# A change to a kernel

A Trainium2 kernel in raw Bass. Each change is traced through the code before it is run; then its result is given, and at the end why.

## The inputs

From the reference program:

~~~python
D_MODEL = 1024
BATCH = 1
SEQ = 512
DEPTH = 2
DEC_BATCH = 8
DEC_SEQ = 1
PAST_LEN = 2048
PAGE_SIZE = 128
N_EVEN = (DEPTH + 1) // 2
N_ODD = DEPTH // 2
D_FF = ((8 * D_MODEL // 3 + 127) // 128) * 128
RMS_EPS = 1e-6
ROPE_THETA = 10000.0
CHUNK = 128
Q_BLOCK = 128
RET_HEADS = 4
RET_DK = D_MODEL // 8
RET_DV = D_MODEL // 4
SSM_HEADS = 16
SSM_HEAD_DIM = 64
SSM_D_INNER = SSM_HEADS * SSM_HEAD_DIM
SSM_STATE = 64
SSM_GROUPS = 2
CONV_W = 4
CONV_DIM = SSM_D_INNER + 2 * SSM_GROUPS * SSM_STATE
HYB_IN = 2 * RET_HEADS * RET_DK + 2 * RET_HEADS * RET_DV + SSM_D_INNER + CONV_DIM + SSM_HEADS
HYB_MIX = RET_HEADS * RET_DV + SSM_D_INNER
MLA_HEADS = 16
Q_LORA = 512
KV_LORA = 256
QK_NOPE = 64
QK_ROPE = 32
V_DIM = 64
MLA_IN = Q_LORA + KV_LORA + QK_ROPE
MLA_SCALE = (QK_NOPE + QK_ROPE) ** -0.5
kernel_name = 'hybrid_retention_ssd_mla_macaron_step'
~~~

The reference program's inputs, by name, type and shape:

~~~text
x_prompt: float32 [1, 512, 1024]
x_sample: float32 [8, 1, 1024]
state_ret: float32 [1, 8, 4, 128, 256]
state_ssm: float32 [1, 8, 16, 64, 64]
state_conv: float32 [1, 8, 3, 1280]
cache_ckv: float32 [1, 160, 128, 256]
cache_krope: float32 [1, 160, 128, 32]
page_table: int32 [8, 16]
norm_ffn1: float32 [2, 1024]
ffn1_w_in: float32 [2, 1024, 5632]
ffn1_w_out: float32 [2, 2816, 1024]
norm_mix: float32 [2, 1024]
norm_ffn2: float32 [2, 1024]
ffn2_w_in: float32 [2, 1024, 5632]
ffn2_w_out: float32 [2, 2816, 1024]
hyb_w_in: float32 [1, 1024, 5392]
hyb_w_out: float32 [1, 2048, 1024]
hyb_conv_w: float32 [1, 4, 1280]
hyb_conv_b: float32 [1, 1280]
hyb_dt_bias: float32 [1, 16]
hyb_a_log: float32 [1, 16]
hyb_d_skip: float32 [1, 16]
hyb_norm_w: float32 [1, 1024]
mla_w_in: float32 [1, 1024, 800]
mla_q_norm_w: float32 [1, 512]
mla_kv_norm_w: float32 [1, 256]
mla_w_uq: float32 [1, 512, 1536]
mla_w_uk: float32 [1, 256, 16, 64]
mla_w_uv: float32 [1, 256, 16, 64]
mla_w_o: float32 [1, 1024, 1024]
final_norm_w: float32 [1024]
~~~

## The kernel

This version passes the check below. Parts that the changes do not touch are left out, as marked.

~~~python
import numpy as np
import concourse.bass as bass
from concourse import mybir
from contextlib import ExitStack
F32 = mybir.dt.float32
F32R = mybir.dt.float32r
I32 = mybir.dt.int32
ALU = mybir.AluOpType
ACT = mybir.ActivationFunctionType
AX = mybir.AxisListType
P = 128
D = 1024
KD = D // P
NP_ = 512
NS = 8
T = NP_ + NS
TH = T // 2
TQ = T // 4
NTT = NP_ // P
FF = 2816
KF = FF // P
EPS = 1e-6
# ... lines 23 to 26 left out
SH, SHD = 16, 64
CONV_W = 4
XBC = 10
MH, NOPE, ROPE, VD = 16, 64, 32, 64
QL, KVL = 512, 256
MLA_SCALE = (NOPE + ROPE) ** -0.5
NEG = -1e30
R = 4
CW = 4 * P
BLOB = 2 * KVL + ROPE
V_FFN1, V_MIX, V_FFN2 = (0, 24), (8, 32), (16, 40)
V_FINAL, V_CONVW, V_CONVB, V_DSKIP, V_HNORM, V_QNORM, V_KVNORM, V_DTB, V_ALOG, V_KEND = 48, 56, 96, 106, 114, 122, 126, 128, 144, 160
V_SEL = 176
V_COLS = 180
# ... lines 41 to 50 left out
    def step(self, name, chunks=0, unused=0):
# ... lines 52 to 94 left out
    for g, after in enumerate(("ssm xT0", "ssm xT1", "ssm prep")):
# ... lines 96 to 160 left out
def program(nc, io, phases=PHASES):
# ... lines 162 to 165 left out
    def at(name, shape, offset, dtype=F32):
        return nc.alloc_sbuf_tensor_at(name, shape, dtype, offset=offset)
# ... lines 168 to 171 left out
    XT, _ = sb("residual", [P, KD, T])
    XH, XH_OFF = sb("x_high", [P, KD, T], F32R)
    XL, XL_OFF = sb("x_low", [P, KD, T], F32R)
    WRAW, _ = sb("w_raw", [P, R, CW])
    WH, WH_OFF = sb("w_high", [P, R, CW], F32R)
    WL, _ = sb("w_low", [P, R, CW], F32R)
    RSTD, RSTD_OFF = sb("rstd", [P, T])
    SQS, SQS_OFF = sb("square_sums", [P, T])
    cursor[0] += 4 * T
    SQT, SQT_OFF = sb("squares", [P, 2, T])
# ... lines 182 to 185 left out
    PV, _ = sb("vectors", [P, V_COLS])
    CON, _ = sb("constants", [P, 5, P])
    REGION = cursor[0]
    IDENT, ONES, UPTO, AFTER, NEGM = (CON[:, i, :] for i in range(5))
# ... lines 190 to 193 left out
    PS = nc.alloc_psum_tensor("psum", [P, 8, 512], F32)
    stack = ExitStack()
    sem = lambda name: stack.enter_context(nc.semaphore(name))
# ... lines 197 to 216 left out
    def bank0(step):
        return 4 * plan.set_of[step]
    def acc(step, banks=4):
        return PS[:, bank0(step):bank0(step) + banks, 0:TH]
    def halves(ap):
        return ap.rearrange("p (b t) -> p b t", b=2)
    def wait_full(eng, step, i=None):
        n = plan.turn_of[step] + 1
        eng.wait_ge(acc_full[plan.set_of[step]], n if i is None else n + i)
    def wait_free(eng, step, i=None):
        n = plan.turn_of[step] + 1
        eng.wait_ge(acc_free[plan.set_of[step]], n if i is None else n + i)
    def acquire(pe, step, i=None):
# ... lines 230 to 245 left out
        step, last, real = plan.chunks[n - R]
# ... lines 247 to 253 left out
    def split_high(act, n, i=None, used=0, split=0, per_slot=0):
# ... lines 255 to 258 left out
        nc.scalar.activation(WH[:, slot, :], WRAW[:, slot, :], ACT.Copy).then_inc(w_high, 1)
# ... lines 260 to 264 left out
    def gemm(pe, step, mtiles, ktiles, rhs, i=None, split=0, before_k=None, cols=TH):
# ... lines 266 to 320 left out
    e.AFTER, e.GU, e.GU_OFF, e.IDENT, e.NEGM, e.ONES = AFTER, GU, GU_OFF, IDENT, NEGM, ONES
    e.PS, e.PV, e.REGION, e.RSTD, e.SQS_OFF, e.RSTD_OFF = PS, PV, REGION, RSTD, SQS_OFF, RSTD_OFF
    e.SQT_OFF, e.UPTO, e.VT_OFF, e.WH, e.WH_OFF, e.WL = SQT_OFF, UPTO, VT_OFF, WH, WH_OFF, WL
    e.XH, e.XH_OFF, e.XL, e.acc, e.acc_free = XH, XH_OFF, XL, acc, acc_free
    e.acc_full, e.acquire, e.at, e.bank0, e.first_wait = acc_full, acquire, at, bank0, first_wait
    e.gemm, e.halves, e.io, e.nc, e.nn_of = gemm, halves, io, nc, nn_of
    e.out_stored, e.pe_stats, e.phases, e.plan, e.sem = out_stored, pe_stats, phases, plan, sem
# ... lines 328 to 333 left out
    def _(sp):
# ... lines 335 to 355 left out
        for pair in range(1, 4):
            tiles = slice(2 * pair, 2 * pair + 2)
            sp.dma_start(XT[:, tiles, :], io["x"][:, tiles, :]).then_inc(x_loaded[pair], 16)
# ... lines 359 to 370 left out
    def _(pe):
        def ffn(f):
            nn = nn_of[f]
            gemm(pe, (f, "in", 0), 2, KD, x_rhs, before_k=first_wait(pe, nn))
# ... lines 375 to 381 left out
            for g in (0, 1):
                gemm(pe, (f, "out", g), 2, KF, h_rhs,
                     before_k=(lambda k: pe.wait_ge(hl_done, done - KF + k + 1)) if g == 0 else None)
# ... lines 385 to 401 left out
    def _(act):
        ahead = [0]
        def splits(k):
            for _ in range(k):
                split_high(act, ahead[0])
                ahead[0] += 1
# ... lines 408 to 423 left out
        def highs(nn, pair, tiles=range(2)):
            for m in tiles:
                t = 2 * pair + m
                nc.scalar.activation(XH[:, t, :], XT[:, t, :], ACT.Copy,
                                     scale=PV[:, norm_col[nn] + t:norm_col[nn] + t + 1]).then_inc(xh_done, 1)
        def roots(nn):
            act.wait_ge(rcp_done, nn + 1)
            nc.scalar.activation(VT[:, 2, :], VT[:, 1, :], ACT.Sqrt).then_inc(root_done, 1)
        def stats(step, nn):
# ... lines 433 to 435 left out
            nc.scalar.activation(RSTD[:].rearrange("p (q t) -> p q t", q=4), PS[:, b0:b0 + 4, TH:TH + TQ],
                                 ACT.Copy).then_inc(rstd_done, 1)
# ... lines 438 to 440 left out
        def hidden_high(f, g, i=None):
# ... lines 442 to 445 left out
            nc.scalar.activation(out, src, ACT.Copy).then_inc(hh_done, 1)
# ... lines 447 to 483 left out
        act.dma_start(PV[:], io["vectors"]).then_inc(v_loaded, 16)
# ... lines 485 to 499 left out
        env.splits, env.squares, env.highs, env.stats = splits, squares, highs, stats
# ... lines 501 to 509 left out
    def _(dve):
        ahead = [0]
        seq = [0]
        def splits(k):
            for _ in range(k):
                split_low(dve, ahead[0])
                ahead[0] += 1
        def link(ins):
            seq[0] += 1
            ins.then_inc(dve_seq, 1)
            dve.wait_ge(dve_seq, seq[0])
        def lows(nn, pair, tiles=range(2)):
# ... lines 522 to 528 left out
        def stats(step, nn):
            dve.wait_ge(stats_full, nn + 1)
            link(nc.vector.tensor_scalar(VT[:, 0, :], PS[:, bank0(step), TH:TH + TQ], 1.0 / D, EPS, ALU.mult, ALU.add))
            nc.vector.reciprocal(VT[:, 1, :], VT[:, 0, :]).then_inc(rcp_done, 1)
# ... lines 533 to 560 left out
        def residual(step, pair, scale):
            wait_full(dve, step)
            if step == (phases[-1], "out", 3):
# ... lines 564 to 568 left out
                dve.sem_inc(last_done, 1)
                return
            x = XT[:, 2 * pair:2 * pair + 2, :].rearrange("p m (b t) -> p (m b) t", b=2)
            nc.vector.scalar_tensor_tensor(x, acc(step), scale, x, ALU.mult,
                                           ALU.add).then_inc(acc_free[plan.set_of[step]], 1)
# ... lines 574 to 620 left out
        env.splits, env.lows, env.stats, env.residual, env.link, env.seq = splits, lows, stats, residual, link, seq
# ... lines 622 to 635 left out
    def _(pool):
        pool.dma_start(CON[:], io["constants"]).then_inc(c_loaded, 16)
        halves_added = [0]
        def norm_sums(nn):
            for pair in range(4):
# ... lines 641 to 644 left out
                if pair == 0:
                    nc.gpsimd.tensor_tensor(SQS[:], SQT[:, 0, :], SQT[:, 1, :], ALU.add).then_inc(squares_added, 1)
                else:
                    pool.wait_ge(squares_added, q - 4)
                    nc.gpsimd.tensor_tensor(SQS[:], SQS[:], SQT[:, 0, :], ALU.add).then_inc(sum_half, 1)
                    halves_added[0] += 1
                    pool.wait_ge(sum_half, halves_added[0])
                    nc.gpsimd.tensor_tensor(SQS[:], SQS[:], SQT[:, 1, :], ALU.add).then_inc(squares_added, 1)
# ... lines 653 to 676 left out
def lay_out(q, phases=PHASES):
# ... lines 678 to 680 left out
    for ph in phases:
        if ph in FFNS:
            l, which = int(ph[1]), {"a": 1, "b": 2}[ph[0]]
# ... lines 684 to 690 left out
        else:
# ... lines 692 to 694 left out
            uq = a["mla_w_uq"][0].reshape(QL, MH, NOPE + ROPE)
            uq = np.concatenate([uq, uq[:, :, 80:], uq[:, :, 64:80]], 2).reshape(QL, MH * P)
            uv = a["mla_w_uv"][0].reshape(2, P, 2, CW).transpose(2, 0, 1, 3).reshape(-1, P, CW)
# ... lines 698 to 728 left out
def hyb_parts(e):
    nc, io, plan, at, sem, PS = e.nc, e.io, e.plan, e.at, e.sem, e.PS
    REGION, ZONE = e.REGION, e.RSTD_OFF
    IDENT, ONES, UPTO, AFTER, PV, RSTD = e.IDENT, e.ONES, e.UPTO, e.AFTER, e.PV, e.RSTD
    acc, bank0, halves = e.acc, e.bank0, e.halves
    wait_full, wait_free, acquire = e.wait_full, e.wait_free, e.acquire
    full = lambda step: e.acc_full[plan.set_of[step]]
    free = lambda step: e.acc_free[plan.set_of[step]]
    nn = e.nn_of["hyb"]
    before = e.phases[nn - 1] if nn else None
# ... lines 739 to 791 left out
    DECB = at("ssm_sample_decay", [P, 64], ZONE + 9632)
# ... lines 793 to 801 left out
    SSS = at("ssm_sample_state", [P, 4, 512], ZONE + 12480)
# ... lines 803 to 818 left out
    sss_loaded, sss_stored = sem("ssm_state_loaded"), sem("ssm_state_stored")
# ... lines 820 to 831 left out
    def pe(pe):
        def transposes(step, items, waits=()):
# ... lines 834 to 988 left out
        hin(16, before_k=e.first_wait(pe, nn))
        e.pe_stats(pe, ("hin", 16), nn)
        hin(21, before_k=e.spread_at(pe, 6, ("hin", 16), nn))
# ... lines 992 to 1001 left out
        hin(18, before_k=dt_turns)
        hin(19, before_k=lambda k: pe.wait_ge(dtt_read, 1) if k == 0 else None)
# ... lines 1004 to 1099 left out
        hin(11, before_k=ret_sample_norm)
# ... lines 1101 to 1113 left out
    def act(act, a):
        def conv_group(g):
# ... lines 1116 to 1124 left out
            nc.scalar.activation(CSO[:, c0:c0 + 2, 2, :], CR[:, own, 515:523], ACT.Copy).then_inc(tails_done, 1)
# ... lines 1126 to 1131 left out
        def read_qk(g):
# ... lines 1133 to 1138 left out
            ins.then_inc(free(step), 1)
        def masked_logs(c):
            if c:
                wait_full(act, ("ssm D", c - 1))
            for h in range(SH):
                ins = nc.scalar.activation(LM[:, h, :], AFTER, ACT.Copy, scale=LA[:, c, h:h + 1])
# ... lines 1145 to 1154 left out
        conv_group(18)
        nc.scalar.activation(DA[:, 0, :], PV[:, V_ALOG:V_ALOG + SH], ACT.Exp)
        act.wait_ge(dt_abs, 1)
# ... lines 1158 to 1166 stand in the diff
        nc.scalar.activation(BC[:, :, NP_:T], SCV[:, 8:10, :], ACT.Silu).then_inc(convs_done, 1)
        for g in range(3):
            a.splits(2)
# ... lines 1170 to 1173 left out
        step = "ssm prep"
        wait_full(act, step)
        b = bank0(step)
        nc.scalar.activation(BTOK[:].rearrange("p c n -> p (c n)"), PS[:, b, :], ACT.Copy)
        nc.scalar.activation(BH8[:], PS[0:NS, b + 3, 0:P], ACT.Copy)
        nc.scalar.activation(DECB[:], PS[:, b + 3, 256:320], ACT.Copy)
        nc.scalar.activation(DEX[:].rearrange("p a b -> p (a b)"), PS[:, b + 3, 128:256], ACT.Exp).then_inc(bh_done, 1)
        act.wait_ge(xd_done, 1)
        nc.scalar.activation(XH8[:], XDS[:], ACT.Copy).then_inc(xh8_done, 1)
# ... lines 1183 to 1188 left out
        for c in range(NTT):
# ... lines 1190 to 1197 left out
            for g in range(2):
                nc.scalar.activation(EM[:, 8 * g:8 * g + 8, :].rearrange("p h i -> p (h i)"),
                                     PS[:, b + 2 * g:b + 2 * g + 2, :].rearrange("p a b -> p (a b)"),
                                     ACT.Exp).then_inc(free(step) if g else em_done, 1)
# ... lines 1202 to 1205 left out
            if c % 2:
                step = ("ssm ys", c // 2)
                wait_full(act, step)
                nc.scalar.activation(YB[:, c // 2, :], PS[:, bank0(step), :], ACT.Copy).then_inc(free(step), 1)
        step = "ret sT"
        wait_full(act, step)
        b = bank0(step)
        nc.scalar.activation(KV8[:], PS[0:NS, b:b + 3, :], ACT.Copy).then_inc(free(step), 1)
        wait_free(act, step)
        def v_tokens(h):
# ... lines 1216 to 1218 left out
            nc.scalar.activation(VTOK[:].rearrange("p j (m e) -> p m j e", m=2),
                                 PS[:, b + 1:b + 3, :].rearrange("p m (j e) -> p m j e", j=NTT), ACT.Copy).then_inc(free(step), 1)
# ... lines 1221 to 1229 left out
        def sample_rows_out(r):
# ... lines 1231 to 1237 left out
            ins.then_inc(free(step), 1)
        v_tokens(0)
        nc.scalar.activation(KH8[:], KV8[:, 0, :], ACT.Copy)
        nc.scalar.activation(VH8[:], KV8[:, 1:3, :].rearrange("p a b -> p (a b)"), ACT.Copy).then_inc(rs_high, 1)
        for h in range(RH):
# ... lines 1243 to 1249 left out
            nc.scalar.activation(RST[:, h, :], PS[:, b + 2, 0:RDV], ACT.Copy).then_inc(free(step), 1)
# ... lines 1251 to 1263 left out
        nc.scalar.activation(RV[:], RV[:], ACT.Sqrt).then_inc(rr_done, 1)
# ... lines 1265 to 1269 left out
        nc.scalar.activation(SV[:], SV[:], ACT.Sqrt).then_inc(sr_done, 1)
# ... lines 1271 to 1273 left out
        for t in range(8):
# ... lines 1275 to 1277 left out
            nc.scalar.activation(YH[:, t, :], XS[:, t, :], ACT.Copy,
                                 scale=PV[:, V_HNORM + t:V_HNORM + t + 1]).then_inc(yh_done, 1)
        act.wait_ge(rvs_done, 1)
        nc.scalar.activation(RVS[:], RVS[:], ACT.Sqrt).then_inc(rrs_done, 1)
# ... lines 1282 to 1284 left out
        for t in range(6):
# ... lines 1286 to 1288 left out
            nc.scalar.activation(XH[:, t, 0:NP_], OB[:, t, 0:NP_], ACT.Copy).then_inc(mh_done, 1)
# ... lines 1290 to 1292 left out
        nc.scalar.activation(XH[:, :, NP_:T], OB[:, :, NP_:T], ACT.Copy).then_inc(osh_done, 1)
        for t in range(6, 8):
            act.wait_ge(og_done, 2)
            nc.scalar.activation(XH[:, t, 0:NP_], OB[:, t, 0:NP_], ACT.Copy).then_inc(mh_done, 1)
# ... lines 1297 to 1308 left out
    def dve(dve, a):
        link = a.link
        def rstd_pair(step, out):
# ... lines 1312 to 1314 left out
            ins.then_inc(free(step), 1)
        def conv_read(g):
# ... lines 1317 to 1323 left out
            ins.then_inc(free(step), 1)
            wait_free(dve, step)
        def conv_tile(g, m):
            c = 2 * (g - 16) + m
            cr = CR[:, 2 * (g % 2) + m, :]
            w = [PV[:, V_CONVW + XBC * k + c:V_CONVW + XBC * k + c + 1] for k in range(CONV_W)]
            dve.wait_ge(tap_done, c + 1)
            for k in range(1, CONV_W):
                ins = nc.vector.scalar_tensor_tensor(CACC[:, m, 0:NP_], cr[:, k:k + NP_], w[k], CACC[:, m, 0:NP_], ALU.mult, ALU.add)
# ... lines 1333 to 1336 left out
        def conv_samples():
            taps = PV[:, V_CONVW:V_CONVW + 4 * XBC].rearrange("p (k c) -> p c k", k=4).unsqueeze(3)
            dve.wait_ge(tails_done, 5)
            nc.vector.tensor_tensor(TAP0[:], SCI[:, :, 0, :], taps[:, :, 0, :].broadcast_to([P, XBC, NS]), ALU.mult)
            link(nc.vector.tensor_tensor(TAPS[:], CSO[:], taps[:, :, 1:4, :].broadcast_to([P, XBC, 3, NS]), ALU.mult))
# ... lines 1342 to 1350 stand in the diff
                src = RAW[:, g % 2, m, :]
                stt = lambda out, i0, i1: nc.vector.scalar_tensor_tensor(out, i0, scale, i1, ALU.mult, ALU.mult)
                if t >= 2:
                    dve.wait_ge(rot_done, t - 1)
                stt(dst, src, CT[:])
                stt(ROT[0:64, m, :], src[64:128], SN[64:128, :])
                link(stt(ROT[64:128, m, :], src[0:64], SN[0:64, :]))
                nc.vector.tensor_tensor(dst, dst, ROT[:, m, :], ALU.add).then_inc(rot_done, 1)
        def x_tokens(v):
# ... lines 1360 to 1367 left out
            ins.then_inc(free(step), 1)
# ... lines 1369 to 1377 left out
        step = ("hin", 21)
        wait_full(dve, step)
        nc.vector.tensor_tensor(halves(DTR[:]), PS[0:SH, bank0(step):bank0(step) + 2, 0:TH], halves(RSTD[0:SH, :]),
                                ALU.mult).then_inc(free(step), 1)
# ... lines 1382 to 1393 left out
        nc.vector.tensor_tensor(DX[0:NS, NTT, :], PS[0:NS, b, 64:80], bias[0:NS], ALU.add).then_inc(dtt_read, 1)
# ... lines 1395 to 1407 left out
        link(nc.vector.tensor_scalar(DS_[:], DE[:], 2.0, None, ALU.add))
        link(nc.vector.reciprocal(DS_[:], DS_[:]))
        link(nc.vector.tensor_tensor(DS_[:], DS_[:], DE[:], ALU.mult))
        link(nc.vector.tensor_tensor(DS2[:], DS_[:], DS_[:], ALU.mult))
# ... lines 1412 to 1425 stand in the diff
            a.splits(1)
        conv_samples()
# ... lines 1428 to 1430 left out
        for g in range(3):
            a.splits(2)
            rotate(g)
# ... lines 1434 to 1436 left out
        step = "ssm prep"
        wait_full(dve, step)
        b = bank0(step)
        nc.vector.tensor_tensor(XDS[:].rearrange("p (h d) -> p h d", d=SHD),
                                PS[0:NS, b + 1:b + 3, :].rearrange("p a (h d) -> p (a h) d", d=SHD),
                                DT[0:NS, NTT, :].unsqueeze(2).broadcast_to([NS, SH, SHD]), ALU.mult).then_inc(xd_done, 1)
        dve.wait_ge(bh_done, 1)
        nc.vector.tensor_tensor(BL8[:], PS[0:NS, b + 3, 0:P], BH8[:].bitcast(F32), ALU.subtract).then_inc(free(step), 1)
# ... lines 1445 to 1452 left out
        def chunk_scores(c):
# ... lines 1454 to 1458 left out
                dve.wait_ge(m_done, 2 * c)
            nc.vector.tensor_tensor(SM[:], PS[:, b:b + 2, 0:P], UPTO.unsqueeze(1).broadcast_to([P, 2, P]), ALU.mult)
# ... lines 1461 to 1469 stand in the diff
                a.splits(1)
                if g:
                    wait_free(dve, ("ssm D", c))
                else:
# ... lines 1474 to 1485 stand in the diff
            dve.wait_ge(kv_full, c + 1)
            if c == 0:
                nc.vector.tensor_copy(SST[:], PS[:, b + 2, :]).then_inc(sst_done, 1)
                dve.wait_ge(dskip_done, 1)
            else:
                for g in range(2):
                    rows = slice(64 * g, 64 * g + 64)
                    s = SST[rows, :].rearrange("p (h d) -> p h d", h=8)
                    ins = nc.vector.tensor_tensor(s, s, DEX[rows, 1, c * SH + 8 * g:c * SH + 8 * g + 8]
                                                  .unsqueeze(2).broadcast_to([64, 8, SHD]), ALU.mult)
                link(ins)
                nc.vector.tensor_tensor(SST[:], SST[:], PS[:, b + 2, :], ALU.add).then_inc(sst_done, 1)
            dve.wait_ge(sst_done, c + 1)
            wait_full(dve, step)
            for g in range(2):
                x = XS[:, 4 * g:4 * g + 4, tok]
                ins = nc.vector.tensor_tensor(x, x, PS[:, b + g, :].rearrange("p (t i) -> p t i", t=4), ALU.add)
# ... lines 1503 to 1508 stand in the diff
                nc.vector.tensor_tensor(SSS[:], SSS[:], PS[:, bank0(step):bank0(step) + 4, :], ALU.add).then_inc(free(step), 1)
                wait_free(dve, step)
            if c < NTT - 1:
                chunk_scores(c + 1)
        def ret_tokens(h):
            step = ("ret T", h)
            wait_full(dve, step)
            nc.vector.tensor_tensor(KTOK[:], PS[:, bank0(step), :].rearrange("p (j d) -> p j d", d=P),
                                    PV[:, V_KEND + 4 * h:V_KEND + 4 * h + 4].unsqueeze(2).broadcast_to([P, NTT, P]),
# ... lines 1518 to 1526 left out
            ins.then_inc(free(step), 1)
        def sample_state(p):
# ... lines 1529 to 1536 left out
            ins.then_inc(free(step), 1)
# ... lines 1538 to 1546 left out
        for i in range(4):
# ... lines 1548 to 1552 left out
            if i == 0:
# ... lines 1554 to 1560 left out
                ins.then_inc(free(step), 1)
# ... lines 1562 to 1575 left out
        def sample_columns():
# ... lines 1577 to 1582 left out
            ins.then_inc(free(step), 1)
# ... lines 1584 to 1588 left out
        step = "ret norm"
        wait_full(dve, step)
        nc.vector.tensor_scalar(RV[:], PS[:, bank0(step), :], 1.0 / RDV, EPS, ALU.mult, ALU.add).then_inc(free(step), 1)
# ... lines 1592 to 1594 left out
        nc.vector.reciprocal(RV[:], RV[:]).then_inc(rv_done, 1)
# ... lines 1596 to 1599 left out
        step = "ssm norm"
        wait_full(dve, step)
        nc.vector.tensor_scalar(SV[:], PS[:, bank0(step), 0:TH], 1.0 / 512, EPS, ALU.mult, ALU.add).then_inc(free(step), 1)
        a.splits(2)
        wait_free(dve, step)
        nc.vector.reciprocal(SV[:], SV[:]).then_inc(sv_done, 1)
        step = "ret spread"
# ... lines 1607 to 1611 left out
        ins.then_inc(free(step), 1)
# ... lines 1613 to 1618 left out
        step = "ssm spread"
# ... lines 1620 to 1627 left out
        dve.sem_inc(free(step), 1)
# ... lines 1629 to 1635 left out
        for t in range(8):
# ... lines 1637 to 1641 left out
            if t == 3:
# ... lines 1643 to 1645 left out
                nc.vector.reciprocal(RVS[:], RVS[:]).then_inc(rvs_done, 1)
# ... lines 1647 to 1658 left out
        nc.vector.tensor_tensor(o, o, RVS[:].unsqueeze(2).broadcast_to([P, RH, 2, NS]), ALU.mult).then_inc(os_done, 1)
# ... lines 1660 to 1679 left out
    def pool(pool, a):
# ... lines 1681 to 1687 left out
        def chunk_logs(c):
            if c:
                wait_full(pool, ("ssm sc", c - 1))
            nc.gpsimd.tensor_copy(LAW[:], LA[:, c, :].rearrange("p (g h) -> p h g", g=2).unsqueeze(3)
                                  .broadcast_to([P, 8, 2, 64])).then_inc(law_done, 1)
# ... lines 1693 to 1712 left out
        pool.dma_start(SSS[:], io["state_ssm"][:, 0:4]).then_inc(sss_loaded, 16)
# ... lines 1714 to 1724 left out
        pool.dma_start(io["ssm_s"][:, 0:4], SSS[:]).then_inc(sss_stored, 16)
# ... lines 1726 to 1729 left out
        pool.dma_start(SSS[:], io["state_ssm"][:, 4:8]).then_inc(sss_loaded, 16)
# ... lines 1731 to 1733 left out
        pool.dma_start(io["ssm_s"][:, 4:8], SSS[:]).then_inc(sss_stored, 16)
# ... lines 1735 to 1785 left out
def mla_parts(e):
    nc, io, plan, at, sem, PS = e.nc, e.io, e.plan, e.at, e.sem, e.PS
    REGION, GU_OFF, ZONE = e.REGION, e.GU_OFF, e.RSTD_OFF
    IDENT, NEGM, ONES, PV, RSTD = e.IDENT, e.NEGM, e.ONES, e.PV, e.RSTD
    acc, bank0, halves = e.acc, e.bank0, e.halves
    wait_full, wait_free, acquire = e.wait_full, e.wait_free, e.acquire
    full = lambda step: e.acc_full[plan.set_of[step]]
    free = lambda step: e.acc_free[plan.set_of[step]]
    nn = e.nn_of["mla"]
    before = e.phases[nn - 1] if nn else None
    XH, XL = e.XH, e.XL
    QF = at("queries", [P, (MH + 2) * T], REGION)
    Q = QF[:, 0:MH * T].rearrange("p (h t) -> p h t", h=MH)
    CKF = QF[:, MH * T:].rearrange("p (c t) -> p c t", c=2)
    QLW = at("sample_q_latent_rows", [P, 1024], ZONE + 5120)
    V = at("values", [P, NTT, MH * VD], REGION + 37440)
    TAB = at("query_scale", [P, T], REGION + 37440)
    TABR = at("rope_table", [P, T], REGION + 39520)
# ... lines 1804 to 1810 stand in the diff
    SCP = at("sample_probs", [P, 2 * PAGE], REGION + 58944)
    OLAT = at("sample_out_latent", [P, 2, MH, NS], REGION + 59968)
    CQF = at("q_latent", [P, 4, T], REGION + 62144)
# ... lines 1814 to 1817 left out
    PTS = at("sample_probs_by_key", [P, 2, P], REGION + 68288)
# ... lines 1819 to 1821 left out
    OS = [at("sample_out0", [P, KVL], REGION + 69312), at("sample_out1", [P, KVL], REGION + 60992)]
# ... lines 1823 to 1825 left out
    WUV = at("w_uv_f32", [P, 2, MH * VD], REGION + 70336)
    WUKT = at("w_uk_by_head", [NOPE, MH, KVL], e.XH_OFF)
    KTT = at("keys", [P, MH, NP_], e.XH_OFF)
# ... lines 1829 to 1835 stand in the diff
        small[0] += size
        return at(name, shape, small[0] - size)
    QT2 = little("sample_q_second", [P, MH, NS])
# ... lines 1839 to 1849 left out
    LC = little("sample_chunk_sum", [P, 2])
    LT = little("sample_sum", [P, 2])
# ... lines 1852 to 1857 stand in the diff
    mx_done, oh_done, ol_done = sem("row_max_done"), sem("out_high_done"), sem("out_low_done")
    ckb_done, init_full, init_free = sem("new_rows_by_head_done"), sem("sample_start_full"), sem("sample_start_read")
    qk_full, turn_full, pv_full = sem("sample_scores_full"), sem("sample_probs_turned"), sem("sample_values_full")
    init_ready = sem("sample_start_ready")
    nm_done, sp_done = sem("sample_less_max_done"), sem("sample_probs_done")
    pts_done, merged, os_done = sem("sample_probs_by_key_done"), sem("sample_out_merged"), sem("sample_out_normed")
    s_part, masks_done = sem("scores_block_full"), sem("masks_ready")
    S_ORDER = (3, 0, 2, 1)
    OT_TILES = [(0, 3), (3, 6), (6, 8)]
    block_of = lambda it, jt: it * (it + 1) // 2 + jt
# ... lines 1868 to 1873 stand in the diff
    def pe(pe):
        def transposes(step, items, waits=()):
# ... lines 1876 to 1882 left out
        e.gemm(pe, ("min", 0), 2, KD, e.x_rhs, before_k=e.first_wait(pe, nn))
        e.pe_stats(pe, ("min", 0), nn)
        e.gemm(pe, ("min", 1), 2, KD, e.x_rhs, before_k=e.spread_at(pe, 3, ("min", 0), nn))
        e.gemm(pe, ("min", 2), 2, KD, e.x_rhs)
        e.gemm(pe, ("min", 3), 1, KD, e.x_rhs)
        step = "mla cnorm"
# ... lines 1889 to 1909 stand in the diff
                mm = nc.tensor.matmul(PS[32 * j:32 * j + 32, b + hg // 2, (hg % 2) * KVL:(hg % 2 + 1) * KVL],
                                      QF[0:NOPE, q:q + 32], WUKT[:, h, :], start=True, stop=True)
# ... lines 1912 to 1916 left out
        def sample_start():
            wait_free(pe, ("uv", 0))
            wait_free(pe, ("uv", 1))
# ... lines 1920 to 1952 left out
        def sample_turns(c):
            pe.wait_ge(sp_done, c + 1)
            if c:
                pe.wait_ge(pts_done, c)
            for p in range(2):
                mm = nc.tensor.transpose(SA[:, (2 + p) * P:(3 + p) * P], SCP[:, p * P:(p + 1) * P], IDENT)
            mm.then_inc(turn_full, 1)
        def sample_values(c):
            blob = BLOBS[c % 3]
            pe.wait_ge(pts_done, c + 1)
# ... lines 1963 to 1968 left out
            mm.then_inc(pv_full, 1)
        for g in range(4):
            e.gemm(pe, ("uk", g), 2, 2, lambda k: (CKH[:, k, :], CKL[:, k, :]), cols=NP_ // 2,
                   before_k=(lambda k: pe.wait_ge(ck_done, k + 1)) if g == 0 else None)
        for g in range(2):
            step = ("uv", g)
# ... lines 1975 to 1985 left out
        def scores(h):
            step = ("att S", h)
# ... lines 1988 to 1994 stand in the diff
                n, (bank, col) = (it + 1) * P, s_place[it]
                nc.tensor.matmul(PS[:, b + bank, col:col + n], Q[:, h, it * P:n], KTT[:, h, 0:n], start=True, stop=False)
# ... lines 1997 to 2008 left out
        for h in range(MH + 1):
# ... lines 2010 to 2021 left out
            if h == 1:
                wait_free(pe, ("uv", 1))
# ... lines 2024 to 2044 left out
        step = "smp T"
# ... lines 2046 to 2053 left out
        step = "smp O"
# ... lines 2055 to 2063 left out
        def wo_first():
# ... lines 2065 to 2067 left out
            for half in range(2):
# ... lines 2069 to 2071 left out
                for k in range(KD):
                    n = plan.first[step] + k // 2
                    for m in range(2):
                        if not half and m == 0:
# ... lines 2076 to 2080 left out
                        for w, x, start, stop in ((wh, XH, k == 0, False), (wh, XL, False, False), (wl, XH, False, k == KD - 1)):
                            mm = nc.tensor.matmul(PS[:, b0 + 2 * m + half, 0:TH], w, x[:, k, cols], start=start, stop=stop)
                    if half and k % 2:
                        mm.then_inc(e.w_used if k < KD - 1 else full(step), 1)
        wo_first()
# ... lines 2086 to 2091 stand in the diff
                a.stats(("min", 0), nn)
            wait_free(act, ("min", g))
            nc.scalar.activation(SQC[:, 2 * g:2 * g + 2, :], CQF[:, 2 * g:2 * g + 2, :], ACT.Square).then_inc(lsq_done, 1)
            for m in range(2):
                t = 2 * g + m
                nc.scalar.activation(XQH[:, t, :], CQF[:, t, :], ACT.Copy,
                                     scale=PV[:, V_QNORM + t:V_QNORM + t + 1]).then_inc(xqh_done, 1)
            if g:
                a.splits(2)
        a.splits(2)
        wait_free(act, ("min", 2))
        nc.scalar.activation(SQC[:, 4:6, :], CKF[:], ACT.Square).then_inc(lsq_done, 1)
# ... lines 2104 to 2125 stand in the diff
            b = bank0(step)
# ... lines 2127 to 2133 stand in the diff
                wait_full(act, ("att TO", h - 2))
                wait_free(act, ("att TO", h - 2))
            b = bank0(step)
            for n, it in enumerate((3, 2, 0, 1)):
# ... lines 2138 to 2142 left out
            ins.then_inc(free(step), 1)
        def sample_exps(c):
            u = c % 2
            act.wait_ge(nm_done, c + 1)
            if c:
                act.wait_ge(turn_full, c)
# ... lines 2149 to 2154 left out
        def turned_high(v):
# ... lines 2156 to 2160 left out
            if v < 2:
                kept = Q[:, 2 * t0 + 1:2 * t1:2, 0:NP_]
                nc.scalar.activation(kept, src, ACT.Copy).then_inc(free(step), 1)
                wait_free(act, step)
                src = kept
            nc.scalar.activation(XH[:, t0:t1, 0:NP_], src, ACT.Copy).then_inc(oh_done, 1)
        exps(0)
        for h in range(MH + 1):
            if h + 1 < MH:
                exps(h + 1)
            else:
# ... lines 2172 to 2177 stand in the diff
        wait_free(act, "smp O")
        nc.scalar.activation(XH[:, :, NP_:T], OTS[:], ACT.Copy).then_inc(oh_done, 1)
        for g in range(4):
# ... lines 2181 to 2191 left out
    def dve(dve, a):
        link = a.link
        def latent(g, out):
# ... lines 2195 to 2197 left out
            nc.vector.tensor_tensor(halves(out[:, 1, :]), acc(step)[:, 2:4, :], halves(RSTD[:]),
                                    ALU.mult).then_inc(free(step), 1)
            wait_free(dve, step)
        def uq(g):
# ... lines 2202 to 2206 left out
            ins.then_inc(free(step), 1)
# ... lines 2208 to 2226 left out
        step = ("min", 3)
        wait_full(dve, step)
        nc.vector.tensor_tensor(halves(KRX[64:128, :]), PS[64:128, bank0(step):bank0(step) + 2, 0:TH],
                                halves(TABK[64:128, :]), ALU.mult).then_inc(free(step), 1)
        wait_free(dve, step)
        link(nc.vector.tensor_copy(KRB[64:96, :], KRX[96:128, :]))
        nc.vector.tensor_tensor(KRT[64:96, :], KRX[64:96, :], KRB[64:96, :], ALU.add).then_inc(kr_done, 1)
        dve.wait_ge(kr_done, 1)
        nc.vector.tensor_copy(KRT[96:128, :], KRT[64:96, :]).then_inc(kr_done, 1)
        link(nc.vector.memset(KRN[:], 0.0))
        nc.vector.tensor_copy(KRN[0:32, :], KRT[64:96, NP_:T])
        a.splits(2)
# ... lines 2239 to 2258 stand in the diff
        for g in range(2, 8):
            uq(g)
        wait_free(dve, ("uq", 7))
# ... lines 2262 to 2264 left out
        link(nc.vector.tensor_tensor(QRM[0:32, 0, :, 0:MH], Q[64:96, :, NP_:T].rearrange("p h s -> p s h"),
                                     QT2[64:96].rearrange("p h s -> p s h"), ALU.add))
        for r in range(1, 4):
            ins = nc.vector.tensor_copy(QRM[32 * r:32 * r + 32, r, :, 0:MH], QRM[0:32, 0, :, 0:MH])
        ins.then_inc(init_ready, 1)
        wait_full(dve, "smp qlat")
        for ct in range(2):
            ins = nc.vector.tensor_copy(CKB[:, ct], CKF[:, ct, NP_:T].unsqueeze(2).broadcast_to([P, NS, 32]))
        ins.then_inc(ckb_done, 1)
# ... lines 2274 to 2286 stand in the diff
            if h >= 2:
                wait_free(dve, ("att S", h - 2))
            for it in S_ORDER:
# ... lines 2290 to 2300 left out
        def sample_start():
# ... lines 2302 to 2308 left out
            dve.sem_inc(init_free, 1)
# ... lines 2310 to 2320 left out
        def sample_probs_by_key(c):
            dve.wait_ge(turn_full, c + 1)
            if c:
                dve.wait_ge(pv_full, c)
            nc.vector.tensor_copy(PTS[:].rearrange("p g k -> p (g k)"), SA[:, 2 * P:4 * P]).then_inc(pts_done, 1)
        def sample_merge(c):
            B, u = c // 8, c % 2
            dve.wait_ge(pv_full, c + 1)
# ... lines 2329 to 2331 left out
            nc.vector.scalar_tensor_tensor(OS[B][:], OS[B][:], CORR[:, u:u + 1], SB[:, 0:KVL], ALU.mult,
                                           ALU.add).then_inc(merged, 1)
        def turned_low(v):
# ... lines 2335 to 2340 left out
            ins.then_inc(ol_done if v < 2 else free(step), 1)
            if v == 2:
                wait_free(dve, step)
                dve.sem_inc(ol_done, 1)
        step = "smp qT"
# ... lines 2346 to 2351 left out
        ins.then_inc(free(step), 1)
        maxima(0)
        sample_start()
        for h in range(MH + 1):
# ... lines 2356 to 2361 left out
            else:
                dve.wait_ge(merged, NCK)
# ... lines 2364 to 2367 left out
            if h < MH:
                wait_free(dve, ("att S", h))
                link(nc.vector.reciprocal(RL[:, h % 2, :], LS[:, h % 2, :]))
# ... lines 2371 to 2373 left out
            if h:
                ins = nc.vector.tensor_tensor(Q[:, (h - 1) // 2 * 2, 0:NP_].rearrange("p (i g d) -> p i g d", i=NTT, g=2)[:, :, (h - 1) % 2, :],
                                              PS[:, b + 2, NTT * VD:2 * NTT * VD].rearrange("p (i d) -> p i d", i=NTT),
                                              RL[:, (h - 1) % 2, :].unsqueeze(2).broadcast_to([P, NTT, VD]), ALU.mult)
            if 0 < h < MH:
                link(ins)
            if h < MH:
# ... lines 2381 to 2387 stand in the diff
            if h == NCK - 1:
                turned_low(0)
        step = "smp T"
        wait_full(dve, step)
        turned = PS[:, bank0(step), :].rearrange("p (b c j g) -> p b c g j", b=2, c=2, j=4)
        for B in range(2):
            for ct in range(2):
                ins = nc.vector.tensor_copy(OLAT[:, ct, :, 4 * B:4 * B + 4], turned[:, B, ct, 0:MH, :])
        ins.then_inc(free(step), 1)
        turned_low(1)
        turned_low(2)
        step = "smp O"
        wait_full(dve, step)
        nc.vector.tensor_copy(OTS[:].rearrange("p t b -> p (t b)"), PS[:, bank0(step), 0:64]).then_inc(free(step), 1)
# ... lines 2402 to 2413 left out
    def pool(pool, a):
# ... lines 2415 to 2420 left out
        pool.dma_start(TABR[:], io["mla_rope"]).then_inc(loaded, 16)
        pool.dma_start(PGT[:], io["page_table"]).then_inc(loaded, 16)
        def chunk_pages(c):
            numbers = nc.values_load_multi_w_load_instructions(PGT[0:1, 8 * c:8 * c + 8], [mybir.EngineType.Pool],
                                                               min_val=0, max_val=N_PHYS - 1)[1]
            for piece, idx in enumerate(numbers):
# ... lines 2427 to 2430 left out
        chunk_pages(0)
        wait_full(pool, ("min", 3))
# ... lines 2433 to 2444 stand in the diff
        for c in range(3, NCK):
            pool.wait_ge(pv_full, c - 2)
            chunk_pages(c)
        pool.wait_ge(pv_full, NCK - 2)
# ... lines 2449 to 2454 left out
def lay_out_mla(a, tile):
    f = np.float32
    pos = np.concatenate([np.arange(NP_), np.full(NS, PAST)]).astype(f)
    half = ROPE // 2
# ... lines 2459 to 2493 left out
~~~

## The check

Each version is built for the chip and then run in the instruction-level simulator with its race detector on. The run must end, and the outputs must be finite and agree with the reference within bounds. A version can fail by a data race, a semaphore race, a deadlock, NaN or inf, wrong values, a read of memory that it has not written, or a refusal by the build. The simulator fills memory that was never written with NaN and refuses most reads of bytes that still belong to an earlier tile.

## Change 1, to the kernel above

~~~diff
--- before.py
+++ after.py
@@ -1158,9 +1158,9 @@
         nc.scalar.activation(DE[:], DE[:], ACT.Exp, scale=-1.0).then_inc(dt_exp, 1)
         a.splits(2)
         conv_group(19)
+        a.splits(2)
         act.wait_ge(dt_done, 1)
         nc.scalar.activation(DX[:, 0, :], LA[:, 4, :], ACT.Exp).then_inc(dx_done, 1)
-        a.splits(2)
         conv_group(20)
         act.wait_ge(scv_done, 1)
         nc.scalar.activation(XS[:, :, NP_:T], SCV[:, 0:8, :], ACT.Silu)
@@ -1342,9 +1342,9 @@
             nc.vector.tensor_tensor(TAP0[:], TAP0[:], PV[:, V_CONVB:V_CONVB + XBC].unsqueeze(2).broadcast_to([P, XBC, NS]), ALU.add)
             link(nc.vector.tensor_reduce(SCV[:], TAPS[:].rearrange("p c k s -> p c s k"), AX.X, ALU.add))
             nc.vector.tensor_tensor(SCV[:], SCV[:], TAP0[:], ALU.add).then_inc(scv_done, 1)
-        def rotate(g):
+        def rotate(g, tiles=range(2)):
             wait_free(dve, ("hin", g))
-            for m in range(2):
+            for m in tiles:
                 t = 2 * g + m
                 dst = (QT if t < 4 else KT)[:, t % 4, :]
                 scale = 1.0 if t < 4 else RDK ** -0.5
@@ -1412,14 +1412,16 @@
         link(nc.vector.tensor_scalar(DH[:], DS2[:], 1.0 / 17, None, ALU.mult))
         for k in range(15, 1, -2):
             link(nc.vector.scalar_tensor_tensor(DH[:], DH[:], 1.0 / k, DS2[:], ALU.add, ALU.mult))
+            if k == 11:
+                a.splits(1)
         link(nc.vector.scalar_tensor_tensor(DH[:], DH[:], 1.0, DS_[:], ALU.add, ALU.mult))
+        a.splits(1)
         link(nc.vector.scalar_tensor_tensor(DT[:], DH[:], 2.0, DP[:], ALU.mult, ALU.add))
         nc.vector.scalar_tensor_tensor(LA[:], DT[:], -1.0, DA[:, 0:1, :].broadcast_to([P, 5, SH]), ALU.mult,
                                        ALU.mult).then_inc(dt_done, 1)
         dve.wait_ge(dx_done, 1)
         nc.vector.tensor_tensor(DECX[:], DX[0:NS, 0:1, :].broadcast_to([NS, NS, SH]),
                                 IDENT[0:NS, 0:NS].unsqueeze(2).broadcast_to([NS, NS, SH]), ALU.mult).then_inc(dx_done, 1)
-        a.splits(2)
         conv_read(20)
         for m in range(2):
             conv_tile(20, m)
@@ -1461,9 +1463,14 @@
             dve.wait_ge(cbe_done, c + 1)
             nc.vector.tensor_tensor(CS[:], BC[:, 1, tok].unsqueeze(1).broadcast_to([P, 8, P]), CS[:], ALU.mult).then_inc(free(step), 1)
             wait_free(dve, step)
+        def state_decay(k):
+            dve.wait_ge(sss_loaded, 16 * (k + 1))
+            s = SSS[:].rearrange("p b (h d) -> p (b h) d", d=SHD)
+            link(nc.vector.tensor_tensor(s, s, DECB[:, 32 * k:32 * k + 32].unsqueeze(2).broadcast_to([P, 32, SHD]), ALU.mult))
         a.splits(2)
         chunk_scores(0)
         a.splits(2)
+        rotate(3, (0,))
         for c in range(NTT):
             k, tok = c // 2, slice(c * P, (c + 1) * P)
             for g in range(2):
@@ -1474,12 +1481,10 @@
                     dve.wait_ge(em_done, c + 1)
                 em = EM[:, 8 * g:8 * g + 8, :]
                 nc.vector.tensor_tensor(em, em, SM[:, g:g + 1, :].broadcast_to([P, 8, P]), ALU.mult).then_inc(m_done, 1)
-            if c % 2 == 0:
-                dve.wait_ge(sss_loaded, 16 * (k + 1))
-                s = SSS[:].rearrange("p b (h d) -> p (b h) d", d=SHD)
-                link(nc.vector.tensor_tensor(s, s, DECB[:, 32 * k:32 * k + 32].unsqueeze(2).broadcast_to([P, 32, SHD]), ALU.mult))
             if c == 0:
-                rotate(3)
+                rotate(3, (1,))
+            if c == 2:
+                state_decay(1)
             rstd_pair(("hin", 4 + c), VTF[:, 2 * c:2 * c + 2, :])
             step = ("ssm y", c)
             b = bank0(step)
@@ -1503,6 +1508,8 @@
             ins.then_inc(free(step), 1)
             wait_free(dve, step)
             a.splits(2)
+            if c == 0:
+                state_decay(0)
             if c % 2 == 0:
                 step = ("ssm outer", k)
                 wait_full(dve, step)
@@ -1804,7 +1811,7 @@
     KRX = at("rotary_parts", [P, T], REGION + 41600)
     KRB = at("rotary_second", [P, T], REGION + 43680)
     TABK = at("key_table", [P, T], REGION + 45760)
-    V2 = at("latent_variance", [P, 2, T], REGION + 47840)
+    V2 = at("latent_variance", [P, 2, TH], REGION + 47840)
     CKH = at("kv_latent_high", [P, 2, T], REGION + 53824, F32R)
     CKL = at("kv_latent_low", [P, 2, T], REGION + 57984, F32R)
     PT = at("probs_by_key", [P, 1280], REGION + 53824)
@@ -1829,7 +1836,6 @@
     PB = [at(f"probs{i}", [P, 1280], ZONE + 5120 * i) for i in range(2)]
     SQC = at("latent_squares", [P, 6, T], GU_OFF)
     KRT = at("rotary_key", [P, T], ZONE + 24960)
-    R2 = at("latent_rstd", [P, 2, T], e.SQT_OFF)
     small = [ZONE + 27648]
     def little(name, shape):
         size = (int(np.prod(shape[1:])) * 4 + 31) // 32 * 32
@@ -1852,6 +1858,7 @@
     loaded, wuk_loaded, wuv_loaded = sem("mla_tables_loaded"), sem("w_uk_loaded"), sem("w_uv_loaded")
     page_loaded = [sem(f"cache_pages_loaded{i}") for i in range(3)]
     lsq_done, xqh_done, xq_done = sem("latent_squares_done"), sem("q_high_done"), sem("q_low_done")
+    lspread_full = sem("latent_rstd_spread")
     lv_done, lr_done = sem("latent_rcp_done"), sem("latent_rstd_done")
     ckn_done, ckh_done, ck_done = sem("kv_normed_done"), sem("kv_high_done"), sem("kv_low_done")
     kr_done, krr_done = sem("rotary_key_done"), sem("keys_rotary_done")
@@ -1868,6 +1875,11 @@
     s_place = [(1, 384), (2, 0), (1, 0), (0, 0)]
     NCK = 2 * NS
     SA, SB = PS[:, bank0(("att S", 1)) + 3, :], PS[:, bank0(("att TO", 0)) + 3, :]
+    keys_half, v_half = sem("keys_first_half_read"), sem("values_first_half_read")
+    def key_columns(copy, step, g, m, hh):
+        b = bank0(step) + 2 * m
+        return copy(KTT[0:64, 4 * g + 2 * m + hh, :].rearrange("p (a t) -> p a t", a=2),
+                    PS[64 * hh:64 * hh + 64, b:b + 2, 0:NP_ // 2])
     def sp(sp, weight_chunks):
         weight_chunks(0, plan.first[("wo", 0)])
         weight_chunks(plan.first[("wo", 0)], None)
@@ -1889,21 +1901,32 @@
         acquire(pe, step)
         pe.wait_ge(lsq_done, 3)
         b = bank0(step)
-        for which, tiles in enumerate((range(4), range(4, 6))):
-            for half in range(2):
-                for t in tiles:
-                    mm = nc.tensor.matmul(PS[:, b + 2 * which + half, 0:TH], ONES, SQC[:, t, half * TH:(half + 1) * TH],
-                                          start=t == tiles[0], stop=t == tiles[-1])
+        for n in range(4):
+            for q in range(4 if n < 2 else 2):
+                t = n + 4 * (q // 2)
+                mm = nc.tensor.matmul(PS[32 * q:32 * q + 32, b, 0:TH], ONES[:, 0:32], SQC[:, t, (q % 2) * TH:(q % 2 + 1) * TH],
+                                      start=n == 0, stop=n == (1 if q >= 2 else 3))
         mm.then_inc(full(step), 1)
+        def latent_spread(k):
+            pe.wait_ge(xq_done, k + 1)
+            if k != 2:
+                return
+            pe.wait_ge(lr_done, 1)
+            b = bank0("mla cnorm")
+            for q in range(4):
+                mm = nc.tensor.matmul(PS[:, b + q, 0:TH], ONES[32 * q:32 * q + 1, :], V2[32 * q:32 * q + 1, 1, :],
+                                      start=True, stop=True)
+            mm.then_inc(lspread_full, 1)
         for g in range(8):
             e.gemm(pe, ("uq", g), 2, 4, lambda k: (XQH[:, k, :], XQL[:, k, :]),
-                   before_k=(lambda k: pe.wait_ge(xq_done, k + 1)) if g == 0 else None)
+                   before_k=latent_spread if g == 0 else None)
         step = "smp qlat"
         acquire(pe, step)
-        wait_free(pe, ("uq", 7))
         pe.wait_ge(wuk_loaded, 16)
         b = bank0(step)
         for hg in range(4):
+            if hg == 3:
+                wait_free(pe, ("uq", 7))
             for j in range(4):
                 h = 4 * hg + j
                 q = h * T + NP_
@@ -1988,7 +2011,7 @@
             acquire(pe, step)
             if h == 0:
                 wait_free(pe, ("uk", 3))
-                pe.wait_ge(krr_done, 1)
+                pe.wait_ge(krr_done, 6)
                 pe.wait_ge(masks_done, 1)
             b = bank0(step)
             for it in S_ORDER:
@@ -2086,6 +2109,10 @@
         for g in range(1, 4):
             e.gemm(pe, ("wo", g), 2, KD, e.x_rhs)
     def act(act, a):
+        def keys_rotary(h0, h1):
+            act.wait_ge(kr_done, 2)
+            nc.scalar.activation(KTT[64:128, h0:h1, :], KRT[64:128, 0:NP_].unsqueeze(1).broadcast_to([64, h1 - h0, NP_]),
+                                 ACT.Copy).then_inc(krr_done, 1)
         for g in range(2):
             a.splits(2 if g else 4)
             if g == 0:
@@ -2104,22 +2131,28 @@
         a.splits(2)
         a.splits(2)
         act.wait_ge(lv_done, 1)
-        nc.scalar.activation(R2[:, 0], V2[:, 0], ACT.Sqrt).then_inc(lr_done, 1)
-        a.splits(2)
-        act.wait_ge(lv_done, 2)
-        nc.scalar.activation(R2[:, 1], V2[:, 1], ACT.Sqrt).then_inc(lr_done, 1)
-        a.splits(2)
+        nc.scalar.activation(V2[:, 1], V2[:, 0], ACT.Sqrt).then_inc(lr_done, 1)
+        a.splits(4)
         act.wait_ge(ckn_done, 2)
         for t in range(2):
             nc.scalar.activation(CKH[:, t, :], CKF[:, t, :], ACT.Copy).then_inc(ckh_done, 1)
         for g in range(6):
             a.splits(2)
+            keys_rotary(3 * g, 3 * g + 3 if g < 5 else MH)
         step = "smp qlat"
         wait_full(act, step)
         b = bank0(step)
         nc.scalar.activation(QLW[:], PS[:, b:b + 2, :].rearrange("p a c -> p (a c)"), ACT.Copy).then_inc(free(step), 1)
         for g in range(4):
-            a.splits(1)
+            step = ("uk", g)
+            if g == 0:
+                a.splits(1)
+            wait_full(act, step)
+            for hh in range(2):
+                ins = key_columns(nc.scalar.copy, step, g, 0, hh)
+            ins.then_inc(keys_half, 1)
+            if g:
+                a.splits(1)
         for g in range(2):
             step = ("uv", g)
             wait_full(act, step)
@@ -2127,7 +2160,7 @@
             if g:
                 nc.scalar.activation(IDR[:], IDENT, ACT.Copy)
                 nc.scalar.activation(NGR[:], NEGM, ACT.Copy).then_inc(masks_done, 1)
-            nc.scalar.activation(V[:, :, g * 512:(g + 1) * 512], PS[:, b:b + 4, :], ACT.Copy).then_inc(free(step), 1)
+            nc.scalar.activation(V[:, 0:2, g * 512:(g + 1) * 512], PS[:, b:b + 2, :], ACT.Copy).then_inc(v_half, 1)
         def exps(h):
             step = ("att S", h)
             if h >= 2:
@@ -2172,6 +2205,10 @@
                 turned_high(h + 1 - MH)
             if h < NCK:
                 sample_exps(h)
+            if NCK - 2 <= h < NCK:
+                act.wait_ge(turn_full, h + 1)
+                act.wait_ge(pv_full, h)
+                nc.scalar.copy(PTS[:].rearrange("p g k -> p (g k)"), SA[:, 2 * P:4 * P]).then_inc(pts_done, 1)
             if 2 <= h < 2 + R:
                 a.splits(1)
         turned_high(2)
@@ -2239,20 +2276,19 @@
         step = "mla cnorm"
         wait_full(dve, step)
         b = bank0(step)
-        nc.vector.tensor_scalar(halves(V2[:, 0, :]), PS[:, b:b + 2, 0:TH], 1.0 / QL, EPS, ALU.mult, ALU.add)
-        nc.vector.tensor_scalar(halves(V2[:, 1, :]), PS[:, b + 2:b + 4, 0:TH], 1.0 / KVL, EPS, ALU.mult,
-                                ALU.add).then_inc(free(step), 1)
-        wait_free(dve, step)
-        nc.vector.reciprocal(V2[:, 0], V2[:, 0]).then_inc(lv_done, 1)
-        dve.wait_ge(lr_done, 1)
-        link(nc.vector.tensor_tensor(TAB[:], TABR[:], R2[:, 0, :], ALU.mult))
+        nc.vector.tensor_scalar(V2[0:64, 1], PS[0:64, b, 0:TH], 1.0 / QL, EPS, ALU.mult, ALU.add)
+        link(nc.vector.tensor_scalar(V2[64:128, 1], PS[64:128, b, 0:TH], 1.0 / KVL, EPS, ALU.mult, ALU.add))
+        nc.vector.reciprocal(V2[:, 0], V2[:, 1]).then_inc(lv_done, 1)
+        dve.wait_ge(lspread_full, 1)
+        nc.vector.tensor_tensor(halves(TAB[:]), halves(TABR[:]), PS[:, b:b + 2, 0:TH], ALU.mult)
+        for t in range(2):
+            ins = nc.vector.scalar_tensor_tensor(halves(CKF[:, t, :]), halves(CKF[:, t, :]), PV[:, V_KVNORM + t:V_KVNORM + t + 1],
+                                                 PS[:, b + 2:b + 4, 0:TH], ALU.mult, ALU.mult)
+            ins.then_inc(ckn_done, 1)
+        dve.wait_ge(ckn_done, 2)
+        dve.sem_inc(free("mla cnorm"), 1)
         uq(0)
-        nc.vector.reciprocal(V2[:, 1], V2[:, 1]).then_inc(lv_done, 1)
         uq(1)
-        dve.wait_ge(lr_done, 2)
-        for t in range(2):
-            nc.vector.scalar_tensor_tensor(CKF[:, t, :], CKF[:, t, :], PV[:, V_KVNORM + t:V_KVNORM + t + 1], R2[:, 1, :],
-                                           ALU.mult, ALU.mult).then_inc(ckn_done, 1)
         for t in range(2):
             dve.wait_ge(ckh_done, t + 1)
             nc.vector.tensor_tensor(CKL[:, t, :], CKF[:, t, :], CKH[:, t, :].bitcast(F32), ALU.subtract).then_inc(ck_done, 1)
@@ -2274,13 +2310,17 @@
         for g in range(4):
             step = ("uk", g)
             wait_full(dve, step)
-            b = bank0(step)
-            for m in range(2):
-                for hh in range(2):
-                    ins = nc.vector.tensor_copy(KTT[0:64, 4 * g + 2 * m + hh, :].rearrange("p (a t) -> p a t", a=2),
-                                                PS[64 * hh:64 * hh + 64, b + 2 * m:b + 2 * m + 2, 0:NP_ // 2])
-            ins.then_inc(free(step), 1)
+            key_columns(nc.vector.tensor_copy, step, g, 1, 0)
+            dve.wait_ge(keys_half, g + 1)
+            key_columns(nc.vector.tensor_copy, step, g, 1, 1).then_inc(free(step), 1)
             a.splits(1)
+        for g in range(2):
+            step = ("uv", g)
+            wait_full(dve, step)
+            b = bank0(step)
+            nc.vector.tensor_copy(V[:, 2, g * 512:(g + 1) * 512], PS[:, b + 2, :])
+            dve.wait_ge(v_half, g + 1)
+            nc.vector.tensor_copy(V[:, 3, g * 512:(g + 1) * 512], PS[:, b + 3, :]).then_inc(free(step), 1)
         def maxima(h):
             step = ("att S", h)
             b = bank0(step)
@@ -2381,7 +2421,7 @@
                 ins = nc.vector.tensor_copy(PT[:], PS[:, b:b + 3, :].rearrange("p a n -> p (a n)")[:, 0:1280])
             ins.then_inc(free(step), 1)
             wait_free(dve, step)
-            if h < NCK:
+            if h < NCK - 2:
                 sample_probs_by_key(h)
             if 2 <= h < 2 + R:
                 a.splits(1)
@@ -2433,12 +2473,11 @@
         pool.dma_start(WUKT[:], io["w_uk_by_head"]).then_inc(wuk_loaded, 16)
         pool.wait_ge(kr_done, 2)
         store(io["kr"], KRT[64:96, :])
-        nc.gpsimd.tensor_copy(KTT[64:128, :, :], KRT[64:128, 0:NP_].unsqueeze(1).broadcast_to([64, MH, NP_])).then_inc(krr_done, 1)
         pool.wait_ge(ckn_done, 2)
         store(io["ckv"], CKF[:])
         wait_full(pool, ("uq", 7))
         chunk_pages(1)
-        pool.wait_ge(krr_done, 1)
+        pool.wait_ge(krr_done, 6)
         pool.wait_ge(init_ready, 1)
         pool.wait_ge(e.out_stored, 16 * a.stores[0])
         chunk_pages(2)
~~~

### Trace

1. Hunks in order.
- Hyb ACT: `a.splits(2)` moves before `wait_ge(dt_done, 1)`.
- `rotate` takes `tiles`.
- Hyb DVE: `a.splits(2)` becomes two `a.splits(1)` inside the dt series.
- `state_decay(k)` holds the old SSS/DECB product. Call 0 moves to the end of c=0; call 1 stays at c=2. `rotate(3)` is halved, with tile 0 before the loop.
- `V2` shrinks to [P,2,TH] and `R2` goes. New semaphores: `lspread_full`, `keys_half`, `v_half`. New helper: `key_columns`.
- PE: "mla cnorm" uses one bank in four quadrants; `latent_spread` runs inside ("uq",0); the uq 7 wait moves to `hg == 3`; krr_done becomes 6.
- ACT: `keys_rotary` runs six times; one sqrt; half of the uk copies, half of the uv copies; PTS copies for h=14,15.
- DVE: new cnorm reader; the other halves of uk and uv; PTS stops at h=13.
- Pool: rotary copy removed, krr wait 6.

2. Do the moved splits make a cycle? ACT runs `conv_group(19)`, high splits, then `wait_ge(dt_done, 1)`. DVE asks for one low split inside the k loop (15,13,11,...), at k=11, and for one after it, both before dt_done. ACT reaches its splits without dt_done. DH is written through `link`, so an inserted split changes no operand. PE's consumption around hin 20 is left out; no printed wait there needs dt_done.

3. `rotate(3, (0,))` waits `wait_free(dve, ("hin", 3))` before chunk 0. Are hin 3's weights split by then? `rstd_pair(("hin", 4))` comes after two further splits and needs all four hin 4 chunks. Two chunks fewer therefore still cover hin 3. ACT's release of hin 3 is in left-out lines; the printed EM exps before or after it need no DVE rotation. Tiles give t=6 then t=7, waits rot_done 5 and 6, the same sequence as before. The bytes under KT and ROT are not fully printed.

4. `state_decay(0)`: waits sss_loaded 16, multiplies, links, then outer 0 is added. `state_decay(1)`: waits 32, at c=2. Each SSS load is decayed once before its add. DECB is already needed at c=2, so the later read at c=0 adds no lifetime.

5. cnorm matmuls. n=0,1: q=0..3; n=2,3: q=0,1. t=n for q<2, t=4+n for q≥2. Starts at n=0; stops at n=3 for q<2 and n=1 for q≥2. Do interleaved groups in bank b wipe each other? Outputs are PS[32q:32q+32], one quadrant each, and the PSUM page in the Trainium skill states that `first_mm` clears only the quadrants written. Groups survive. Every partition of bank b, columns 0:260, is written, and the last matmul carries the increment, PE completing in order.

6. DVE: V2[0:64,1] from q=0,1 with 1/QL; V2[64:128,1] with 1/KVL; the link covers both; reciprocal to V2[:,0], lv_done 1. ACT: sqrt of V2[:,0] into V2[:,1], lr_done 1. The overwrite of V2[:,1] follows its reader through lv_done. V2 ends at REGION+49920, inside its old range.

7. `latent_spread`: k=0 waits xq 1; k=1 waits 2; k=2 waits 3 and lr_done 1, then four matmuls with K=1 at partitions 0,32,64,96. Are the operands legal? lhsT [1,128] and rhs [1,260] share a start partition, one of the four legal row positions. Unordered matmuls from different row tiles of one tiling mode may not write the same bank and quadrant; outputs are banks b+0..b+3, so they do not. Bank b's statistics were read before lv_done. Mapping: b,b+1 are the q halves; b+2,b+3 the kv halves, matching DVE's reads.

8. Is uq 0 on another set? `bank0` is 4*set, so there are two; the plan is left out. The old flow had cnorm freed before uq 1 by the same turns. If sets alternate, uq 0 is on the other and uq 1 waits for `dve.sem_inc(free("mla cnorm"), 1)`. That follows `wait_ge(ckn_done, 2)`, with one increment per t, so all reads, TAB's included, are done. Each DVE instruction has one PSUM tensor input.

9. Can ACT or DVE block PE at k=2? The sqrt follows the same splits as before. `a.splits(4)` needs four uses that can reach uq 1; uq 1 needs only XQ, its split weights and cnorm's release, which needs lspread_full, already reached at uq 0 k=2. No cycle in the printed waits.

10. smp qlat: hg 0..2 reads heads 0..11 without uq 7. The slice `q:q + 32` with T=520 runs 24 columns into head h+1. Head 11 reads into head 12, written by uq 6. With alternating sets, `acquire` waits for uq 6's release, so heads 12 and 13 are complete. Head 13's slice would touch head 14, but it is in hg=3, after `wait_free(pe, ("uq", 7))`.

11. `keys_rotary`: ranges 0-3, 3-6, 6-9, 9-12, 12-15, 15-16: all 16 heads, six increments; both printed waiters ask 6. KTT overlays XH/XL and WUKT. kr_done 2 follows DVE's `wait_full` of min 3, so PE has finished with XH/XL. WUKT uses partitions 0-63, this writes 64-127. KRT is now read after uq 7; could chunk 1's pages land on it? The kr store also reads KRT and is only waited for (`out_stored`) before `chunk_pages(2)`. A blob 1 over KRT would already race with that store; blob 2 is guarded by krr 6.

12. uk: ACT reads banks b,b+1 (m=0), heads 4g,4g+1; DVE reads b+2,b+3, heads 4g+2,4g+3. DVE waits keys_half g+1 before its last copy, whose increment frees the set. Splits: ACT g=0 splits first, g≥1 after its copy; DVE's low split follows its release, so uk g+1 can proceed. Does uk 1 have its chunk? With 14 min and 16 uq chunks, and the ring's lead of R=4, ACT has split all four uk chunks before this loop. KTT[0:64] overwrites WUKT only after uk 0 full, which follows qlat on PE.

13. uv: ACT writes V[:,0:2] from b,b+1; DVE V[:,2], waits v_half, V[:,3], frees. Banks disjoint, all four covered. V overlays TAB, TABR, KRX, KRB, TABK and V2; their readers end before uv. DVE now waits for uv before "smp qT"; PE's place for that step is left out. It cannot sit between the printed uk loop and uv loop, and placed before uk it would have blocked DVE's uk loop already.

14. PTS: DVE increments pts_done 14 times; ACT makes it 15 and 16. Can they mix? ACT waits `pv_full, h`; at h=14 that needs values(13), which waited pts_done 14. Ordered. At h=15 it needs values(14), hence 15. Same wait protects PTS from overwriting. SA's turned half is now read by ACT at h=14,15: could DVE read the next scores in the same bank? PE's order is left out, but turns(c) does not wait for DVE's reading of scores c+1, so those come after turns(c), and PE's overwrite must already wait pts_done. ACT's sample_exps(h) precedes its turn_full wait, so turns(14) and turns(15) can be fed.

15. Weighing: no fault follows from the printed lines. The riskiest access is the spread into the cnorm banks inside uq 0, closed by `pe.wait_ge(lr_done, 1)` before and `dve.wait_ge(ckn_done, 2)` with `sem_inc` after. What remains uncertain is the plan's set order and the early rotation's overlaid bytes. The forecast is a pass.

Verdict before the run: it passes the check (chance of passing: 82 in 100).

### Result

The version passed the check. It also gave the right result on a Trainium2 chip.

## Why change 1 passed

A near version failed with a data race:

~~~text
RaceCondition: Single-core race (core 0)
WRITE(cache_pages2_173) without proper synchronization with prior op READ(rotary_key_180) which is Activation instruction #967, but this WRITE is only synchronized with Activation instructions through #966. The current op is SDMA packets on SWDGE queue 0 (qPoolDynamic) engines 0,1,2,3,4,5,6,7,8,9,10,11,12,13,14,15 (#80 on engine 0).
Prior Instruction I-14663 : ACT Activation wait:S[rotary_key_done]>=2 out=[dt.float32@keys_176_set+531968:[[8192, 64], [1, 512]]] in=[dt.float32@rotary_key_180_set+33280:[[520, 64], [1, 512]], 0, 1, 0] func=ActivationFunctionType.Copy  update:S[keys_rotary_done]++1
[cut]
~~~

From that version to this one:

~~~diff
--- before.py
+++ after.py
@@ -2478,4 +2478,5 @@
         wait_full(pool, ("uq", 7))
         chunk_pages(1)
+        pool.wait_ge(krr_done, 6)
         pool.wait_ge(init_ready, 1)
         pool.wait_ge(e.out_stored, 16 * a.stores[0])
~~~

The weakest place is the move of the rotary-key copy off Pool. Before, Pool read `KRT` itself and waited `krr_done` 1 before `chunk_pages(2)`. Now ACT reads `KRT` in six `keys_rotary` calls, each adding one to `krr_done`, and Pool's printed `pool.wait_ge(krr_done, 6)` before `chunk_pages(2)` waits for all six.

The near version differs by that one line. Its message names the pair: a write of `cache_pages2` against ACT #967's read of `rotary_key`. The output offset fits the last call: 531968 = 64·8192 + 15·512, head 15, one head of 512 columns; the input offset 33280 = 64·520 is partition 64. So the unordered reader is `keys_rotary(15, MH)`. The write was ordered through #966, so neither `init_ready` nor `out_stored` covered the last call: `out_stored` counts finished stores, and the kr store is another reader of `KRT`.

The deciding rule is that a DMA may overwrite bytes that another engine's compute instructions read only after a wait that covers the last of those reads. The message applies it, and the SBUF overlap comes from the message, since the blob addresses are not printed. The count of six comes from the code. A threshold of 1 would be met by the first call (not run).

The trace in hindsight. Step 11 decided the case: it counted ranges 0-3 to 15-16 as six increments, saw that `out_stored` covers the kr store, and closed blob 2 with krr 6. Step 15 ranked the cnorm spread as riskier, while the near run failed at step 11's place. Steps 3, 8, 10 and 12 rested on the left-out plan, set order or ring lead; step 11 on unprinted blob addresses, step 13 on PE's place for "smp qT", step 14 on PE's left-out order. The simulator pass settles these doubts for the check, and the chip run gave the right result.

To carry over. When a read of a buffer moves to another engine and is split into several instructions, check that the DMA reusing its bytes waits for the full new count; a wait on another reader, such as a store, need not cover it.
